# A change to a kernel

A Trainium2 kernel in raw Bass. Each change is traced through the code before it is run; then its result is given, and at the end why.

## The inputs

From the reference program:

~~~python
D_MODEL = 1024
BATCH = 1
SEQ = 256
DEPTH = 1
CHUNK = 64
EPS = 1e-6
GLA_HEADS = 4
GLA_DK = 64
GLA_DV = 128
GLA_GATE_RANK = 16
GLA_GATE_TAU = 16.0
GLA_GATE_BIAS_INIT = 2.0
ATT_HEADS = 8
ATT_DH = 64
N_BACK_CHUNKS = 8
BAND_CHUNKS = N_BACK_CHUNKS + 1
REL_CLIP = 256
MASK_VALUE = -1e30
N_EXPERTS = 32
TOP_K = 4
D_FF = D_MODEL
SWIGLU_ALPHA = 1.702
SWIGLU_LIMIT = 7.0
MOE_BLOCK = 256
GLA_QK_W = GLA_HEADS * GLA_DK
GLA_V_W = GLA_HEADS * GLA_DV
ATT_W = ATT_HEADS * ATT_DH
MIX_W = GLA_V_W + ATT_W
IN_SIZES = (GLA_QK_W, GLA_QK_W, GLA_V_W, GLA_GATE_RANK, GLA_V_W, ATT_W, ATT_W, ATT_W)
IN_W = sum(IN_SIZES)
IN_SPLITS = [int(s) for s in np.cumsum(IN_SIZES)[:-1]]
kernel_name = "hybrid_gla_bandattn_moe_block"
_drawn_inputs = setup_inputs
def setup_inputs(seed: int = 0) -> dict:
    key = jax.random.key(seed)
    ks = jax.random.split(key, 17)
    f32 = jnp.float32
    L, D = DEPTH, D_MODEL
    nrm = lambda k, shape, s: jax.random.normal(k, shape, f32) * s
    return {
        "x": nrm(ks[0], (BATCH, SEQ, D), 1.0),
        "norm1_g": 1.0 + nrm(ks[1], (L, D), 0.02),
        "w_in": nrm(ks[2], (L, D, IN_W), D ** -0.5),
        "gla_gate_up": nrm(ks[3], (L, GLA_GATE_RANK, GLA_QK_W), GLA_GATE_RANK ** -0.5),
        "gla_gate_bias": GLA_GATE_BIAS_INIT + nrm(ks[4], (L, GLA_QK_W), 0.1),
        "gla_norm_g": 1.0 + nrm(ks[5], (L, GLA_DV), 0.02),
        "q_norm_g": 1.0 + nrm(ks[6], (L, ATT_DH), 0.02),
        "k_norm_g": 1.0 + nrm(ks[7], (L, ATT_DH), 0.02),
        "rel_bias": nrm(ks[8], (L, ATT_HEADS, 2 * REL_CLIP + 1), 0.3),
        "w_out": nrm(ks[9], (L, MIX_W, D), MIX_W ** -0.5),
        "norm2_g": 1.0 + nrm(ks[10], (L, D), 0.02),
        "router_w": nrm(ks[11], (L, D, N_EXPERTS), D ** -0.5),
        "router_b": nrm(ks[12], (L, N_EXPERTS), 0.01),
        "moe_w_in": nrm(ks[13], (L, N_EXPERTS, D, 2 * D_FF), D ** -0.5),
        "moe_b_in": nrm(ks[14], (L, N_EXPERTS, 2 * D_FF), 0.01),
        "moe_w_out": nrm(ks[15], (L, N_EXPERTS, D_FF, D), D_FF ** -0.5),
        "moe_b_out": nrm(ks[16], (L, N_EXPERTS, D), 0.01),
    }
def setup_inputs(seed=0):
    import zlib
    import numpy as np
    out = dict(_drawn_inputs(seed))
    spreads = {}
    factors = {'q_norm_g': 3.012,
     'k_norm_g': 8.0,
     'moe_b_in': 8.0,
     'moe_b_out': 8.0,
     'gla_norm_g': 2.912,
     'router_b': 2.815}
    for name, (base, spread) in spreads.items():
        noise = np.random.default_rng([zlib.crc32(name.encode()), seed]).standard_normal(out[name].shape)
        drawn = base * np.exp(spread * noise) if base else spread * noise
        out[name] = __import__('jax').numpy.asarray(drawn.astype(out[name].dtype))
    for name, factor in factors.items():
        out[name] = (out[name] * factor).astype(out[name].dtype)
    return out
~~~

## The kernel

This version passes the check below. Parts that the changes do not touch are left out, as marked.

~~~python
import math
from contextlib import ExitStack
import concourse.bass as bass
from concourse import mybir
P = 128
D = 1024
S = 256
T = S // P
CHUNK = 64
NCH = S // CHUNK
KD = D // P
EPS = 1e-6
# ... lines 13 to 16 left out
NE, TOPK, F = 32, 4, 1024
ALPHA, LIMIT = 1.702, 7.0
SIG_LIMIT = 1.0 / (1.0 + math.exp(-ALPHA * LIMIT))
GROUP = 512
# ... lines 21 to 32 left out
SPARE_F = 2048
ROWS_IN, ROWS_OUT = 2, 4
CHUNK_F = ROWS_IN * 2 * F
RING = 8
IN_CHUNKS = 2 * KD // ROWS_IN
JOB_CHUNKS = IN_CHUNKS + 2 * KD // ROWS_OUT
ITER_CHUNKS = PAIRS * JOB_CHUNKS
PLACES = {0: 4, 1: 5, 2: 6, 3: 7, 4: 8, 5: 0, 6: 1, 7: 9, 8: 2, 9: 3, 10: 10,
          11: 4, 12: 5, 13: 6, 14: 7, 15: 8, 16: 0, 17: 1, 18: 2, 19: 3, 20: 4, 21: 5, 22: 6, 23: 7}
# ... lines 42 to 48 stand in the diff
PIECES.update({2 * JOB_CHUNKS - 2: 4, 2 * JOB_CHUNKS - 1: 4})
F32 = mybir.dt.float32
F32R = mybir.dt.float32r
BF16 = mybir.dt.bfloat16
I32 = mybir.dt.int32
U32 = mybir.dt.uint32
ALU = mybir.AluOpType
ACT = mybir.ActivationFunctionType
AX = mybir.AxisListType.X
def build(nc, x, norm1_g, w_in, gla_gate_up, gla_gate_bias, gla_norm_g, q_norm_g, k_norm_g,
          rel_bias, w_out, norm2_g, router_w, router_b, moe_w_in, moe_b_in, moe_w_out,
          moe_b_out, out):
    with ExitStack() as ctx:
        def sb(name, shape, dt=F32):
            return ctx.enter_context(nc.sbuf_tensor(name, shape, dt))
        def sem(name):
            return ctx.enter_context(nc.semaphore(name))
        with nc.sbuf_tensor("below_area", [P, RING * CHUNK_F + T * D], F32):
            with nc.sbuf_tensor("mix_parts", [P, 15104], F32R) as mix_parts:
                mixes = mix_parts[:, :]
        with nc.sbuf_tensor("below_acc", [P, RING * CHUNK_F], F32):
            with nc.sbuf_tensor("acc_place", [P, CHUNK_F], F32) as acc_place:
# ... lines 71 to 73 left out
        ring = sb("ring", [P, RING, CHUNK_F])
        acc = sb("acc", [P, T, D])
        area = sb("area", [P, 15104])
# ... lines 77 to 90 left out
        gains = sb("gains", [P, 19 + KD])
        w_router = sb("w_router", [P, KD, NE])
# ... lines 93 to 103 left out
        def part(base, off, *dims):
            n = 1
            for d in dims:
                n *= d
            v = base[:, off:off + n]
            if len(dims) == 1:
                return v
            names = "abc"[:len(dims)]
            return v.rearrange("p (%s) -> p %s" % (" ".join(names), " ".join(names)),
                               **{c: d for c, d in zip(names, dims)})
        def split_part(off, *dims):
            return part(parts, off, *dims)
        hT_high, hT_low = (split_part(i * KD * S, KD, S) for i in range(2))
        w_high = [split_part(2 * KD * S + i * 2 * GROUP, 2, GROUP) for i in range(SPLITS)]
        w_low = [split_part(2 * KD * S + (SPLITS + i) * 2 * GROUP, 2, GROUP) for i in range(SPLITS)]
        hT = part(area, 0, KD, S)
        mixT = hT
        proj = part(area, 2048, T, 6 * GROUP)
        proj_parts = mixes[:, 2048:2048 + T * 6 * GROUP]
        o = 8192
        gla_qT = part(area, o, 2, S)
        log_a = part(area, o + 512, T, S)
        decay_tok = part(area, o + 1024, T, S)
        k_dec = part(area, o + 1536, T, S)
        state = part(area, o + 2048, NCH, 2, S)
        x_squares = part(area, 2048, T, D)
        gla_o = part(area, o + 4096, T, GROUP)
        out_gate = part(area, o + 5120, T, GROUP)
        lrT = part(area, o + 6144, S)
        w_lr = part(area, o + 6400, KD, 32)
        gate_up = part(area, o + 4096, S)
        gate_bias = part(area, o + 4352, S)
        z = part(area, o + 4608, T, S)
        params = part(area, o + 6784, P)
        row_gains = area[32:36, o + 6656:o + 6912]
# ... lines 139 to 147 left out
        bias_raw = part(spare, 5 * SPARE_F, D)
        bias_staged = [part(area, o + 5632, D // 2).bitcast(BF16), part(spare, 5 * SPARE_F + D, D // 2).bitcast(BF16),
                       part(area, o + 5120, D // 2).bitcast(BF16)]
        w_buf = [part(spare, (12 + 2 * (PLACE[g] % 2)) * SPARE_F, KD, GROUP) for g in range(6)]
        w_out_half = [part(spare, (14 - 2 * i) * SPARE_F, KD // 2, D) for i in range(2)]
        proj_cols = [(t * 6 + 2 * i) * GROUP for t in range(T) for i in range(3)]
        mix_high = [part(proj_parts, proj_cols[i % SPLITS], 2, GROUP) for i in range(8)]
        mix_low = [part(proj_parts, proj_cols[3 + i % SPLITS], 2, GROUP) for i in range(8)]
        mix_high[6], mix_low[6] = part(mixes, 1024, 2, GROUP), part(mixes, o + 1024, 2, GROUP)
# ... lines 157 to 162 stand in the diff
        y_high, y_low = part(mixes, 7168, 2, GROUP), part(mixes, 8192, 2, GROUP)
        act_t = part(area, 8192, 2, GROUP)
        x1 = [part(area, at, T, GROUP) for at in (2048, 5120)]
        x1T = [part(area, at, KD, P) for at in (7168, 9216)]
        logits_T = part(area, 4096, S)
        xeT = [part(area, at, KD, P) for at in (4096, 9216)]
        squares2 = [part(area, at, GROUP // 2).bitcast(BF16) for at in (14464, 14464, 14720, 4352)]
        gather_high, gather_low = part(mixes, 14464, S), part(mixes, 14720, S)
        pick = [part(area, 3072 + 256 * i, T, P) for i in range(PAIRS)]
        pick_gated = [part(area, 3584 + 256 * i, T, P) for i in range(PAIRS)]
        bias_pick = [part(area, 14336 + 64 * i, 64).bitcast(BF16) for i in range(PAIRS)]
        onehot = part(area, 14464, T * TOPK, NE)
        gated_hot = part(area, 14720, T * TOPK, NE)
        route_tmp = part(area, 14976, T, NE)
        bank = [ctx.enter_context(nc.psum_tensor(f"bank{i}", [P, 512], F32)) for i in range(8)]
        g1_in, g1_turned, g1_ready = map(sem, ("g1_in", "g1_turned", "g1_ready"))
        x_in0, params_in, small_in, rel_in, bias_in = map(sem, ("x_in0", "params_in", "small_in", "rel_in", "bias_in"))
        x_in = [x_in0, sem("x_in1")]
        out_stored = sem("out_stored")
        w_first_full = [sem(f"w_first_full{i}") for i in range(4)]
        w_in_full = [None] + [sem(f"w_in_full{g}") for g in range(1, 6)]
# ... lines 184 to 194 stand in the diff
        params_turned, gains_ready = map(sem, ("params_turned", "gains_ready"))
        hT_psum, hT_written, hT_high_ready, hT_low_ready = map(
            sem, ("hT_psum", "hT_written", "hT_high_ready", "hT_low_ready"))
        w_high_ready, w_low_ready, units_used = map(sem, ("w_high_ready", "w_low_ready", "units_used"))
        proj_ready = sem("proj_ready")
        lr_psum, lr_ready, z_psum, z_ready, abs_z, log_ready = map(sem, ("lr_psum", "lr_ready", "z_psum", "z_ready", "abs_z", "log_ready"))
        qk_squared, qk_summed, qk_root, qk_normed = map(sem, ("qk_squared", "qk_summed", "qk_root", "qk_normed"))
        qkT_psum, qkT_ready = map(sem, ("qkT_psum", "qkT_ready"))
        score_psum, score_ready, max_ready, exp_ready, prob_ready = map(
            sem, ("score_psum", "score_ready", "max_ready", "exp_ready", "prob_ready"))
        glaq_psum, glaq_ready = map(sem, ("glaq_psum", "glaq_ready"))
        rev_psum, rev_exp, kdec_ready = map(sem, ("rev_psum", "rev_exp", "kdec_ready"))
        probT_psum, probT_ready, probT_dve = map(sem, ("probT_psum", "probT_ready", "probT_dve"))
        u_psum, state_ready = map(sem, ("u_psum", "state_ready"))
        att_psum, att_ready = map(sem, ("att_psum", "att_ready"))
        gate_sig, gla_psum, gla_squared, gla_summed, gla_root, gla_normed = map(
            sem, ("gate_sig", "gla_psum", "gla_squared", "gla_summed", "gla_root", "gla_normed"))
        glaT_psum, glaT_ready = map(sem, ("glaT_psum", "glaT_ready"))
        mix_psum, x1_ready, rows_used, first_pick_ready = map(sem, ("mix_psum", "x1_ready", "rows_used", "first_pick_ready"))
        sq2, root2, rstd2 = map(sem, ("sq2", "root2", "rstd2"))
        mix_high_ready, mix_low_ready, mix_units_used = map(sem, ("mix_high_ready", "mix_low_ready", "mix_units_used"))
        att_low_ready, gla_low_ready, gate_applied = map(sem, ("att_low_ready", "gla_low_ready", "gate_applied"))
        sq2_bias, logitT_psum, logitT_ready = map(sem, ("sq2_bias", "logitT_psum", "logitT_ready"))
        x1T_psum, x1T_act, x1T_dve, logit_psum, top_ready, top_expd = map(
            sem, ("x1T_psum", "x1T_act", "x1T_dve", "logit_psum", "top_ready", "top_expd"))
        mask_ready, rank_psum, count_psum, slots_ready, flags_ready = map(
            sem, ("mask_ready", "rank_psum", "count_psum", "slots_ready", "flags_ready"))
        gated_ready, bias_pick_ready = map(sem, ("gated_ready", "bias_pick_ready"))
        chunks_used, route_ready, pack_psum, pack_ready, hidden_psum = map(
            sem, ("chunks_used", "route_ready", "pack_psum", "pack_ready", "hidden_psum"))
        lin_clipped, sig_ready, gate_ready, hidden_ready = map(
            sem, ("lin_clipped", "sig_ready", "gate_ready", "hidden_ready"))
        hiddenT_psum, hiddenT_ready, gatherT_psum, gatherT_ready = map(
            sem, ("hiddenT_psum", "hiddenT_ready", "gatherT_psum", "gatherT_ready"))
        y_psum, y_ready, comb_psum, comb_added = map(sem, ("y_psum", "y_ready", "comb_psum", "comb_added"))
        y_low_ready, gather_low_ready = map(sem, ("y_low_ready", "gather_low_ready"))
        G1, G2, GN, GQ, GK, G2ROW = 0, KD, 2 * KD, 2 * KD + 1, 2 * KD + 2, 2 * KD + 3
        block = ctx.enter_context(nc.Block())
        MIX_UNITS = ((2, 0), (2, 1), (3, 0), (3, 1), (0, 0), (1, 0), (0, 1), (1, 1))
# ... lines 234 to 239 stand in the diff
            return isinstance(it, int) and it < PLACED_ITERS
        def slot_of_chunk(c):
            return (c + 5) % RING
        def flag_column(quad, rnd):
            return (rnd - 1) * ITERS + quad
        def all_rounds(eng, run, last=None, more=None):
# ... lines 246 to 276 left out
        def _(sp):
# ... lines 278 to 283 left out
            def fill(buf, full, quad, c, piece=None, pieces=1):
                job, r = divmod(c, JOB_CHUNKS)
                if r < IN_CHUNKS:
                    k, e = divmod(r, 2)
                    rows = slice(k * ROWS_IN * P, (k + 1) * ROWS_IN * P)
                    src = moe_w_in[0, bass.ds(quad * EPI + 2 * job + e, 1), rows, :]
                    src = src.rearrange("a (p b) f -> p a (b f)", b=ROWS_IN)
                else:
                    k, e = divmod(r - IN_CHUNKS, 2)
                    rows = slice(k * ROWS_OUT * P, (k + 1) * ROWS_OUT * P)
                    src = moe_w_out[0, bass.ds(quad * EPI + 2 * job + e, 1), rows, :]
                    src = src.rearrange("a (p b) d -> p a (b d)", b=ROWS_OUT)
                if piece is not None:
                    width = CHUNK_F // pieces
                    cols = slice(piece * width, (piece + 1) * width)
                    buf, src = buf[:, cols], src[:, :, cols]
                sp.dma_start(buf.rearrange("p (a f) -> p a f", a=1), src).then_inc(full, 16)
            def fill_ring(slot, quad, c):
                fill(ring[:, slot, :], ring_full[slot], quad, c)
            def fill_piece(slot, quad, c, i):
                fill(ring[:, slot, :], ring_full[slot] if i == PIECES[c] - 1 else piece_full[c][i], quad, c, i,
                     PIECES[c])
# ... lines 306 to 312 stand in the diff
                c = GROUP_COL[0]
                sp.dma_start(w_buf[0][:, 2 * i:2 * i + 2, :],
                             w_in[0, 2 * i * P:2 * (i + 1) * P, c:c + GROUP].rearrange("(k p) n -> p k n", p=P))\
                    .then_inc(w_first_full[i], 16)
            load_group(AK)
            sp.dma_start(params[8:16, :], norm2_g[0].rearrange("(k p) -> k p", p=P)).then_inc(params_in, 16)
            sp.dma_start(row_gains, norm2_g[0].rearrange("(k n) -> k n", k=4)).then_inc(params_in, 16)
# ... lines 320 to 334 left out
            for b in range(2):
                sp.dma_start(bias_raw[32 * b:32 * b + 32, :], moe_b_in[0, :, b * D:(b + 1) * D]).then_inc(bias_in, 16)
            sp.dma_start(bias_raw[64:96, :], moe_b_out[0]).then_inc(bias_in, 16)
# ... lines 338 to 342 left out
            load_group(GV)
            for t in range(T):
                keys = P * (t + 1)
                off = REL_CLIP + P * t - (keys - 1)
                sp.dma_start(rel[t], bass.AP(rel_bias.tensor, rel_bias.offset + off,
                                              [[1, P], [2 * REL_CLIP + 1, AH], [1, keys]])).then_inc(rel_in, 16)
# ... lines 349 to 355 stand in the diff
                                 bias_staged[i][32 * n:32 * n + 32, :]).then_inc(bias_placed, 16)
            sp.wait_ge(w_low_ready, 4 * UNITS)
            load_group(OG)
            sp.wait_ge(score_psum, 6)
            sp.wait_ge(score_ready, 6)
            fill_first(0)
# ... lines 362 to 368 left out
            sp.wait_ge(bias_placed, 16 * 9)
# ... lines 370 to 377 left out
            fill_first(2)
            sp.wait_ge(glaT_psum, 2)
            fill_first(4)
            sp.wait_ge(mix_low_ready, 8)
            fill_first(3)
            sp.wait_ge(x1_ready, 4)
            fill_first(10)
            sp.wait_ge(logitT_psum, 2)
            fill_first(7)
# ... lines 387 to 401 stand in the diff
                        last_in_place_used(n)
                        fill_first(n)
                        continue
                    slot = slot_of_chunk(c)
                    if static(it, ITERS - 1) and c in PIECES:
                        if c % 2 == 0:
                            sp.wait_ge(chunks_used, it * ITER_CHUNKS + c - RING + 2)
# ... lines 409 to 411 left out
                        continue
                    sp.wait_ge(chunks_used, it * ITER_CHUNKS + c - RING + 1)
                    fill_ring(slot, quad, c)
            def store(n):
                dh, t = divmod(n, 2)
                cols = slice(dh * GROUP, (dh + 1) * GROUP)
# ... lines 418 to 429 left out
        def _(pool):
# ... lines 431 to 437 left out
            pool.affine_select(out=ident[:, :], in_=ident[:, :], compare_op=ALU.not_equal, fill=1.0,
# ... lines 439 to 447 left out
            step(pool.affine_select(out=later[:, :], in_=ones[:, :], compare_op=ALU.is_gt, fill=0.0,
                                    base=0, pattern=[[-1, P]], channel_multiplier=1))
            step(pool.affine_select(out=area[:, o:o + P], in_=ones[:, :], compare_op=ALU.is_gt, fill=0.0,
                                    base=0, pattern=[[1, P]], channel_multiplier=-1))
            step(pool.tensor_copy(earlier[:, :], area[:, o:o + P]))
# ... lines 453 to 459 left out
                           allow_small_or_imprecise_dtypes=True))
            step(pool.iota(pair_first[:, :], [[2, NE // 2]], base=0, channel_multiplier=0,
                           allow_small_or_imprecise_dtypes=True))
            for i in range(3):
                step(pool.iota(expert_diff[32 * i:32 * i + 32, :], [[-1, 2], [0, 64]], base=0,
                               channel_multiplier=1, allow_small_or_imprecise_dtypes=True))
# ... lines 466 to 472 stand in the diff
            units = [0]
            def high_parts(count):
                for n in range(units[0], units[0] + count):
                    at, i = divmod(n, UNITS)
                    g = ORDER[at]
                    act.wait_ge(w_in_full[g] if at else w_first_full[i], 16)
                    if n >= SPLITS:
                        act.wait_ge(units_used, n - SPLITS + 1)
                    act.activation(w_high[n % SPLITS], w_buf[g][:, 2 * i:2 * i + 2, :], ACT.Copy)\
                        .then_inc(w_high_ready, 1)
                units[0] += count
            def hT_high_part(n):
                half, t = divmod(n, 2)
                act.wait_ge(hT_written, n + 1)
                act.activation(hT_high[:, 4 * half:4 * half + 4, t * P:(t + 1) * P],
                               hT[:, 4 * half:4 * half + 4, t * P:(t + 1) * P], ACT.Copy)\
# ... lines 489 to 493 left out
            def project_out(g):
                at = PLACE[g]
                act.wait_ge(units_used, UNITS * (at + 1))
                for t in range(T):
                    act.activation(proj[:, t, g * GROUP:(g + 1) * GROUP], bank[4 + 2 * (at % 2) + t][:, :],
                                   ACT.Copy, scale=stat[:, t:t + 1]).then_inc(proj_ready, 1)
# ... lines 500 to 510 left out
            def turned(n):
# ... lines 512 to 514 left out
                act.activation(dst[:, 2 * (n % 2):2 * (n % 2) + 2, :],
                               bank[(2, 3, 0, 1)[n]][:, :].rearrange("p (a b) -> p a b", a=2), ACT.Copy,
# ... lines 517 to 525 left out
            def probs_turned(n):
                act.wait_ge(probT_psum, n + 1)
                dst = probT[0][:, 4 * (n % 2):4 * (n % 2) + 4, P * (n // 2):P * (n // 2) + P]
                act.activation(dst, bank[4 + n % 2][:, :].rearrange("p (a b) -> p a b", a=4), ACT.Copy)\
                    .then_inc(probT_ready, 1)
            mix_units = [0]
            def mix_high_parts(count):
                for u in range(mix_units[0], mix_units[0] + count):
                    if u >= SPLITS:
                        act.wait_ge(mix_units_used, u - SPLITS + 1)
                    act.activation(mix_high[u], mix_weights(u), ACT.Copy).then_inc(mix_high_ready, 1)
                mix_units[0] += count
            def heads_mixed(n):
                act.wait_ge(att_psum, n + 1)
                act.activation(mixT_high[:, 4 + 2 * n:6 + 2 * n, :], bank[n][:, :].rearrange("p (a b) -> p a b", a=2),
                               ACT.Copy).then_inc(att_ready, 1)
# ... lines 542 to 558 left out
            act.activation(lrT, bank[0][:, 0:S], ACT.Copy).then_inc(lr_ready, 1)
            high_parts(1)
            squares(0)
            high_parts(1)
            roots(0)
            high_parts(1)
            act.wait_ge(z_ready, 1)
# ... lines 566 to 581 stand in the diff
            high_parts(1)
            act.wait_ge(abs_z, 2)
            act.wait_ge(consts_ready, 1)
            act.activation(decay_tok, k_dec, ACT.Ln, bias=ones[:, 0:1]).then_inc(abs_z, 1)
            project_out(GQK)
            high_parts(2)
            turned(2)
# ... lines 589 to 591 left out
            act.activation(gla_qT, bank[2][:, :].rearrange("p (a b) -> p a b", a=2), ACT.Copy,
# ... lines 593 to 610 left out
            act.wait_ge(bias_placed, 16 * 9)
# ... lines 612 to 638 left out
            for n in range(2):
                act.wait_ge(glaT_psum, n + 1)
                act.activation(mixT_high[:, 2 * n:2 * n + 2, :], bank[4 + n][:, :].rearrange("p (a b) -> p a b", a=2),
                               ACT.Copy, scale=gains[:, GN:GN + 1]).then_inc(glaT_ready, 1)
            mix_high_parts(2)
            def squares_of_x1(dh, t):
                act.wait_ge(x1_ready, 2 * t + dh + 1)
                if dh and t == 0:
                    act.wait_ge(sq2, 1)
                act.activation(squares2[2 * t + dh], x1[dh][:, t, :], ACT.Square,
                               accum_out=stat[:, 32 + 2 * dh + t:33 + 2 * dh + t]).then_inc(sq2, 1)
            def x1_turned(t, half):
                act.wait_ge(x1T_psum, 2 * t + half + 1)
                act.activation(x1T[t][:, 4 * half:4 * half + 4, :],
                               bank[2 + 2 * t + half][:, :].rearrange("p (a b) -> p a b", a=4), ACT.Copy).then_inc(x1T_act, 1)
# ... lines 654 to 668 left out
            act.activation(x1T[1][:, 6:8, :], bank[0][:, 0:256].rearrange("p (a b) -> p a b", a=2), ACT.Copy)\
# ... lines 670 to 675 left out
            def run(it, quad, rnd):
                for a in range(PAIRS):
# ... lines 678 to 682 left out
                    for hf in range(2):
                        act.wait_ge(hiddenT_psum, 2 * j + hf + 1)
                        act.activation(actT[:, 4 * hf:4 * hf + 4, :],
                                       bank[4 + hf][:, :].rearrange("p (a b) -> p a b", a=4), ACT.Copy)\
                            .then_inc(hiddenT_ready, 1)
                        if hf == 0:
                            act.wait_ge(gatherT_psum, j + 1)
                            act.activation(gather_high, bank[0][:, 0:S], ACT.Copy).then_inc(gatherT_ready, 1)
                    for dh in range(2):
                        act.wait_ge(y_psum, 2 * j + dh + 1)
                        act.activation(y_high[:, dh, :], bank[6 + dh][:, :], ACT.Copy).then_inc(y_ready, 1)
            all_rounds(act, run)
        @block.vector
        def _(dve):
# ... lines 697 to 702 left out
            dve.tensor_copy(gains[:, 0:KD], bank[6][:, 0:KD]).then_inc(g1_ready, 1)
# ... lines 704 to 714 left out
            def hT_quarter(n):
                half, t = divmod(n, 2)
                dve.wait_ge(hT_psum, n + 1)
                g = gains[:, G1 + 4 * half:G1 + 4 * half + 4].unsqueeze(2)
                dve.tensor_tensor(hT[:, 4 * half:4 * half + 4, t * P:(t + 1) * P],
                                  bank[2 * t + half][:, :].rearrange("p (c s) -> p c s", c=4),
                                  g.to_broadcast([P, 4, P]), ALU.mult).then_inc(hT_written, 1)
            def hT_low_part(n):
                half, t = divmod(n, 2)
                dve.wait_ge(hT_high_ready, n + 1)
                at = slice(4 * half, 4 * half + 4), slice(t * P, (t + 1) * P)
                dve.tensor_tensor(hT_low[:, at[0], at[1]], hT[:, at[0], at[1]], hT_high[:, at[0], at[1]],
                                  ALU.subtract).then_inc(hT_low_ready, 1)
            def sums(g):
                for t in range(T):
                    dve.wait_ge(qk_squared, 2 * g + t + 1)
                    dve.tensor_reduce(stat[:, 64 + 16 * g + 8 * t:72 + 16 * g + 8 * t],
                                      square[:, t * GROUP:(t + 1) * GROUP].rearrange("p (h d) -> p h d", h=AH),
                                      AX, ALU.add).then_inc(qk_summed, 1)
# ... lines 734 to 741 left out
            def add_bias(t):
                if t == 0:
                    for b in range(2):
                        dve.wait_ge(score_psum, b + 1)
                        dve.scalar_tensor_tensor(scores[0][:, b::2, :], bank[b][:, :].rearrange("p (a k) -> p a k", a=4),
                                                 ADH ** -0.5, rel[0][:, b::2, ::-1], ALU.mult, ALU.add)\
                            .then_inc(score_ready, 1)
                else:
                    for n in range(4):
                        b, half = n % 2, n // 2
                        dve.wait_ge(score_psum, 3 + n)
                        dve.scalar_tensor_tensor(scores[1][:, 4 * half + b:4 * half + b + 3:2, :],
                                                 bank[n][:, :].rearrange("p (a k) -> p a k", a=2),
                                                 ADH ** -0.5, rel[1][:, 4 * half + b:4 * half + b + 3:2, ::-1],
                                                 ALU.mult, ALU.add).then_inc(score_ready, 1)
# ... lines 757 to 790 left out
            dve.tensor_copy(gains[:, KD:G2ROW], bank[2][:, KD:G2ROW])
            dve.tensor_copy(gains[:, G2ROW:], bank[3][:, 0:KD]).then_inc(gains_ready, 1)
            low_parts(1)
            low_parts(1)
            sums(0)
            low_parts(1)
            normalise(0)
            dve.wait_ge(small_in, 16 * 8)
            dve.wait_ge(z_psum, 2)
            for t in range(T):
                ins = dve.scalar_tensor_tensor(z[:, t, :], bank[1][:, t * S:(t + 1) * S], stat[:, t:t + 1], gate_bias,
# ... lines 802 to 818 stand in the diff
                              gains[:, G2:G2 + KD].unsqueeze(2).to_broadcast([P, KD, NE]), ALU.mult)\
                .then_inc(router_scaled, 1)
            low_parts(1)
            dve.wait_ge(abs_z, 3)
            dve.wait_ge(z_ready, 1)
            dve.scalar_tensor_tensor(log_a, z, 0.0, decay_tok, ALU.min, ALU.subtract).then_inc(log_ready, 1)
            dve.wait_ge(rel_in, 32)
# ... lines 826 to 843 left out
            for n in range(NCH):
                t, c = divmod(n, 2)
                ub = bank[2 * c + t]
                for pr in range(2):
                    for b in range(2):
# ... lines 849 to 852 left out
                        else:
                            ins = dve.scalar_tensor_tensor(state[rows, n, pr, cols], state[rows, n - 1, pr, cols],
                                                           stat[rows, 24 + 4 * pr + n:25 + 4 * pr + n], u,
                                                           ALU.mult, ALU.add)
# ... lines 857 to 875 left out
            for t in range(T):
                dve.wait_ge(gla_squared, t + 1)
                dve.tensor_reduce(stat[:, 112 + 4 * t:116 + 4 * t],
                                  gla_square[:, t * GROUP:(t + 1) * GROUP].rearrange("p (h d) -> p h d", h=GH),
                                  AX, ALU.add).then_inc(gla_summed, 1)
# ... lines 881 to 898 left out
            def residual(dh, t):
                dve.wait_ge(mix_psum, 2 * t + dh + 1)
                dve.tensor_tensor(x1[dh][:, t, :], bank[(6, 7, 0, 1)[2 * t + dh]][:, :],
                                  acc[:, t, dh * GROUP:(dh + 1) * GROUP], ALU.add).then_inc(x1_ready, 1)
            def half_of_squares(t):
                dve.wait_ge(sq2, 2 * t + 1)
                dve.tensor_scalar(stat[:, 36 + t:37 + t], stat[:, 32 + t:33 + t], 1.0 / D, EPS, ALU.mult, ALU.add)\
# ... lines 906 to 912 left out
            def choose(t):
                dve.wait_ge(rstd2, t + 1)
                dve.wait_ge(logit_psum, t + 1)
                step(dve.scalar_tensor_tensor(route_tmp[:, t, :], bank[3 - t][:, S:S + NE], stat[:, t:t + 1],
                                              b_router[:, :], ALU.mult, ALU.add))
# ... lines 918 to 936 left out
            def place_in_slots(t):
                dve.scalar_tensor_tensor(slot_of[:, t, 0, :], bank[4 + t][:, 0:NE], 1.0, mask[:, t, :], ALU.add, ALU.mult)\
# ... lines 939 to 964 left out
            def later_slots():
                for r in range(1, ROUNDS):
                    ins = dve.tensor_scalar(slot_of[:, :, r, :], slot_of[:, :, 0, :], -1.0 * SLOTS * r, None, ALU.add)
# ... lines 968 to 978 left out
            def spread_gates():
                dve.wait_ge(top_expd, 2)
                step(dve.tensor_reduce(stat[:, 4:6], top_exp[:, :, :], AX, ALU.add))
# ... lines 982 to 988 left out
                for t in range(T):
                    ins = dve.tensor_reduce(gates[:, t, :], gated_hot[:, TOPK * t:TOPK * (t + 1), :].rearrange("p k e -> p e k"),
                                      AX, ALU.add)
# ... lines 992 to 1022 left out
            def low_results(j):
                dve.wait_ge(gatherT_ready, j + 1)
                dve.tensor_tensor(gather_low, bank[0][:, 0:S], gather_high, ALU.subtract).then_inc(gather_low_ready, 1)
                for dh in range(2):
                    dve.wait_ge(y_ready, 2 * j + dh + 1)
                    dve.tensor_tensor(y_low[:, dh, :], bank[6 + dh][:, :], y_high[:, dh, :], ALU.subtract)\
                        .then_inc(y_low_ready, 1)
            def combine(j):
                for n in range(4):
                    dh, t = divmod(n, 2)
                    dve.wait_ge(comb_psum, 4 * j + n + 1)
                    v = acc[:, t, dh * GROUP:(dh + 1) * GROUP]
                    so_far = x1[dh][:, t, :] if static(j, 0) else v
                    dve.tensor_tensor(v, bank[4 + n][:, :], so_far, ALU.add).then_inc(comb_added, 1)
            def run(it, quad, rnd):
                j = it * PAIRS
                first = static(it, 0)
# ... lines 1040 to 1060 left out
                if not static(it, ITERS - 1):
# ... lines 1062 to 1070 left out
        def _(pe):
# ... lines 1072 to 1076 left out
            pe.transpose(bank[6][:, 0:KD], params[0:KD, :], ident[0:KD, 0:KD]).then_inc(g1_turned, 1)
            keep_warm(3)
            for half in range(2):
                for t in range(T):
                    pe.wait_ge(x_in[t], 16)
                    for k in range(4 * half, 4 * half + 4):
                        ins = pe.transpose(bank[2 * t + half][:, (k % 4) * P:(k % 4 + 1) * P],
# ... lines 1084 to 1086 left out
            def project(g, between):
# ... lines 1088 to 1090 left out
                for i in range(UNITS):
# ... lines 1092 to 1094 left out
                    for t in range(T):
                        if at == 0:
                            pe.wait_ge(hT_low_ready, 2 * (i // 2) + t + 1)
                        for kk in range(2):
                            k = 2 * i + kk
                            for h, w in ((hT_high, high), (hT_high, low), (hT_low, high)):
                                ins = pe.matmul(bank[4 + 2 * (at % 2) + t][:, :], h[:, k, t * P:(t + 1) * P], w[:, kk, :],
                                                start=(k == 0 and w is high and h is hT_high),
                                                stop=(k == KD - 1 and h is hT_low))
# ... lines 1104 to 1106 left out
            def low_rank():
                pe.wait_ge(small_in, 16 * 8)
                pe.wait_ge(hT_written, 4)
                for k in range(KD):
# ... lines 1111 to 1114 left out
            def turn_params():
                pe.wait_ge(params_in, 16 * 7)
                pe.transpose(bank[2][:, 0:19], params[0:19, :], ident[0:19, 0:19])
                for b in range(ROWS_IN):
                    ins = pe.transpose(bank[3][:, b:KD:ROWS_IN], row_gains[:, b::ROWS_IN], ident[32:36, 32:36])
# ... lines 1120 to 1156 left out
            def score(t):
# ... lines 1158 to 1163 left out
                for half in range(1 if t == 0 else 2):
                    width = 4 if t == 0 else 2
                    for i in range(width):
                        pr = half * width + i
                        for b in range(2):
                            rows = slice(64 * b, 64 * b + 64)
                            ins = pe.matmul(bank[2 * half + b][:, i * keys:(i + 1) * keys],
# ... lines 1171 to 1239 left out
            def mix_passes(u, t, rows):
                pair, dh = MIX_UNITS[u]
                for kk in rows:
                    k = 2 * pair + kk
                    for m, w in ((mixT_high, mix_high[u]), (mixT_high, mix_low[u]), (mixT_low, mix_high[u])):
                        ins = pe.matmul(bank[(6, 7, 0, 1)[2 * t + dh]][:, :], m[:, k, t * P:(t + 1) * P], w[:, kk, :],
# ... lines 1246 to 1258 left out
            def turn_x1(t, half):
                pe.wait_ge(x1_ready, 2 * t + half + 1)
                for k in range(4):
                    into = bank[0][:, (k - 2) * P:(k - 1) * P] if t and half and k > 1 else \
                        bank[2 + 2 * t + half][:, k * P:(k + 1) * P]
                    ins = pe.transpose(into, x1[half][:, t, k * P:(k + 1) * P], ident[:, :])
                ins.then_inc(x1T_psum, 1)
            def logits(t, half):
                for i in range(4):
                    k = 4 * half + i
                    ins = pe.matmul(bank[(6, 2)[t]][32 * i:32 * i + 32, 0:P], w_router[:, k, :], x1T[t][:, k, :],
                                    start=(half == 0), stop=(half == 1), skip_group_check=True)
                if half:
# ... lines 1272 to 1279 left out
            def pack_first(t, columns):
                for c in columns:
                    rows, b = divmod(c, ROWS_IN)
                    at = (rows % 2) * ROWS_IN * P + b
                    ins = pe.matmul(bank[6 + c // 4][:, (c % 4) * P:(c % 4 + 1) * P],
                                    x1[rows // 2][:, t, at:at + ROWS_IN * P - 1:ROWS_IN], pick[0][:, t, :],
# ... lines 1286 to 1324 left out
            pe.wait_ge(bias_placed, 16 * 9)
# ... lines 1326 to 1338 left out
            pack_first(0, range(6, KD))
            def pack(j, a, first):
# ... lines 1341 to 1343 left out
                for c in range(KD):
                    rows, b = divmod(c, ROWS_IN)
                    at = (rows % 2) * ROWS_IN * P + b
                    for t in range(T):
                        ins = pe.matmul(bank[6 + c // 4][:, (c % 4) * P:(c % 4 + 1) * P],
                                        x1[rows // 2][:, t, at:at + ROWS_IN * P - 1:ROWS_IN], pick[a][:, t, :],
                                        start=(t == 0), stop=(t == T - 1))
                        if a == 1 and c == 0 and t == 0:
                            ins.then_inc(chunks_used, 1)
                    if c % 4 == 3:
                        ins.then_inc(pack_psum, 1)
            def chunk(it, c):
                return places[PLACES[it * ITER_CHUNKS + c]] if placed(it) else ring[:, slot_of_chunk(c), :]
# ... lines 1357 to 1363 stand in the diff
                pieces = PIECES[c] if static(it, ITERS - 1) and c in PIECES else 1
                if b * pieces % count:
                    return
                i = b * pieces // count
                if i < pieces - 1:
                    pe.wait_ge(piece_full[c][i], 32 if i == 0 and c in IN_HALVES else 16)
                else:
                    arrived(it, c)
            def arrived(it, c):
                if placed(it):
                    n = it * ITER_CHUNKS + c
                    pe.wait_ge(place_full[PLACES[n]], 16 * [PLACES[m] for m in range(n + 1)].count(PLACES[n]))
                    return
                slot = slot_of_chunk(c)
                fills = c // RING + 1 + FIRST_FILLS[slot] - PLACED_ITERS * (ITER_CHUNKS // RING)
                pe.wait_ge(ring_full[slot], it * (16 * (ITER_CHUNKS // RING)) + 16 * fills)
            def up(it, j, a, first):
                if first:
                    pe.wait_ge(route_ready, 1)
                    pack_first(1, range(KD))
# ... lines 1384 to 1389 left out
                for k in range(KD):
                    if k % (KD // 2) == 0:
                        pe.wait_ge(pack_ready, 2 * j + 1 + 2 * k // KD)
                    rows, b = divmod(k, ROWS_IN)
                    c = a * JOB_CHUNKS + 2 * rows
                    for e in range(2):
                        row_arrived(it, c + e, b, ROWS_IN)
                    for n in (0, 2, 1, 3):
                        for e in range(2):
                            f = b * 2 * F + n * GROUP
                            ins = pe.matmul(bank[n][64 * e:64 * e + 64, :], xeT[a][:, k, 64 * e:64 * e + 64],
                                            chunk(it, c + e)[:, f:f + GROUP],
# ... lines 1402 to 1408 stand in the diff
            def turn(j, a, hf):
                pe.wait_ge(hidden_ready, 2 * j + hf + 1)
                for i in range(4):
                    ins = pe.transpose(bank[4 + hf][:, i * P:(i + 1) * P], act_t[:, hf, i::ROWS_OUT], ident[:, :])
                    if a == 1 and hf == 0 and i == 0:
                        ins.then_inc(chunks_used, 1)
# ... lines 1415 to 1420 left out
            def out_bias(j, a):
# ... lines 1422 to 1424 left out
                for dh in range(2):
                    c0 = 2 * D + dh * GROUP
                    pe.matmul(bank[6 + dh][:, :], bias_pick[a], bias_parts[:, c0:c0 + GROUP],
                              start=True, stop=False, skip_group_check=True)
            def down(it, j, a, first):
                def slice_of(k, dh):
                    rows, b = divmod(k, ROWS_OUT)
# ... lines 1432 to 1440 stand in the diff
                        ins.then_inc(y_psum, 1)
                for k in range(KD):
                    rows, b = divmod(k, ROWS_OUT)
                    if b == 0:
                        pe.wait_ge(hiddenT_ready, 2 * j + 1 + rows)
                    if k == 2:
                        turn(j, a, 1)
                    for e in range(2):
                        row_arrived(it, a * JOB_CHUNKS + IN_CHUNKS + 2 * rows + e, b, ROWS_OUT)
                    for dh in range(2):
                        slice_of(k, dh)
            def spread(j):
                pe.wait_ge(gatherT_ready, j + 1)
                pe.wait_ge(gather_low_ready, j + 1)
                for dh in range(2):
                    pe.wait_ge(y_low_ready if dh else y_ready, 2 * j + 1 + dh)
                    for t in range(T):
                        tokens = slice(t * P, (t + 1) * P)
                        ins = pe.matmul(bank[4 + 2 * dh + t][:, :], gather_high[:, tokens], y_high[:, dh, :],
                                        start=True, stop=False)
                        if dh == 0 and t == 0:
                            ins.then_inc(chunks_used, 1)
                        pe.matmul(bank[4 + 2 * dh + t][:, :], gather_low[:, tokens], y_high[:, dh, :],
                                  start=False, stop=False)
                        pe.wait_ge(y_low_ready, 2 * j + 1 + dh)
                        pe.matmul(bank[4 + 2 * dh + t][:, :], gather_high[:, tokens], y_low[:, dh, :],
                                  start=False, stop=True).then_inc(comb_psum, 1)
            def run(it, quad, rnd):
                first = static(it, 0)
# ... lines 1470 to 1508 left out
~~~

## The check

Each version is built for the chip and then run in the instruction-level simulator with its race detector on. The run must end, and the outputs must be finite and agree with the reference within bounds. A version can fail by a data race, a semaphore race, a deadlock, NaN or inf, wrong values, a read of memory that it has not written, or a refusal by the build. The simulator fills memory that was never written with NaN and refuses most reads of bytes that still belong to an earlier tile.

## Change 1, to the kernel above

~~~diff
--- before.py
+++ after.py
@@ -42,7 +42,9 @@
 PLACED_ITERS = 2
 PLACES.update({n: (8, 0, 1, 2, 3, 4, 5, 6, 7)[(n - ITER_CHUNKS) % 9] for n in range(ITER_CHUNKS, PLACED_ITERS * ITER_CHUNKS)})
 PREFETCHED = 11
-IN_HALVES = (JOB_CHUNKS + IN_CHUNKS + 1, JOB_CHUNKS + IN_CHUNKS + 2, JOB_CHUNKS + IN_CHUNKS + 3)
+EARLY_HALVES = (11, 12)
+IN_HALVES = EARLY_HALVES + (18, 19, 21, 22, 23)
+HALF_PLACED = 21
 AREA_LATE, AREA_LAST, ACC_PLACE = RING, RING + 1, RING + 2
 FIRST_FILLS = [list(PLACES.values()).count(s) for s in range(RING)]
 PIECES = {c: 2 for c in range(JOB_CHUNKS + IN_CHUNKS - 4, 2 * JOB_CHUNKS - 2)}
@@ -157,6 +159,7 @@
         mixT_high = part(mixes, 0, KD, S)
         mixT_low = part(mixes, o, KD, S)
         places = [ring[:, s, :] for s in range(RING)] + [part(area, 10240, CHUNK_F), part(area, 6144, CHUNK_F), over_acc]
+        half_place = part(area, 0, CHUNK_F // 2)
         sig = part(area, 6144, 2, GROUP)
         actT = part(area, 6144, KD, P)
         lin_c = part(area, 7168, 2, GROUP)
@@ -184,11 +187,11 @@
         w_out_full = [sem(f"w_out_full{b}") for b in range(2)]
         ring_full = [sem(f"ring_full{s}") for s in range(RING)]
         place_full = ring_full + [sem("area_late_full"), sem("area_last_full"), sem("acc_place_full")]
+        early_half_full = {c: sem(f"early_half_full{c}") for c in EARLY_HALVES}
         piece_full = {c: [sem(f"piece_full{c}_{i}") for i in range(PIECES[c] - 1)] for c in PIECES}
         result_ready = sem("result_ready")
         pool_step, ident_ready, consts_ready, pads_ready = map(sem, ("pool_step", "ident_ready", "consts_ready", "pads_ready"))
-        bias_one, bias_high, bias_rest, bias_mid, bias_split, bias_placed = map(
-            sem, ("bias_one", "bias_high", "bias_rest", "bias_mid", "bias_split", "bias_placed"))
+        bias_step, bias_placed = map(sem, ("bias_step", "bias_placed"))
         vec_step = sem("vec_step")
         sq1, root1, rstd1 = map(sem, ("sq1", "root1", "rstd1"))
         router_scaled = sem("router_scaled")
@@ -234,6 +237,8 @@
         def mix_weights(u):
             pair, dh = MIX_UNITS[u]
             return w_out_half[pair // 2][:, 2 * (pair % 2):2 * (pair % 2) + 2, dh * GROUP:(dh + 1) * GROUP]
+        def half_full(c):
+            return early_half_full[c] if c in EARLY_HALVES else piece_full[c][0]
         def static(it, n):
             return isinstance(it, int) and it == n
         def placed(it):
@@ -306,7 +311,8 @@
             def fill_first(c):
                 fill(places[PLACES[c]], place_full[PLACES[c]], c // ITER_CHUNKS, c % ITER_CHUNKS)
             def fill_half(c, half):
-                fill(places[PLACES[c]], place_full[PLACES[c]] if half else piece_full[c][0], 0, c, half, 2)
+                place = half_place if c == HALF_PLACED and half == 0 else places[PLACES[c]]
+                fill(place, place_full[PLACES[c]] if half else half_full(c), 0, c, half, 2)
             def last_in_place_used(c):
                 sp.wait_ge(chunks_used, max(n for n in range(c) if PLACES[n] == PLACES[c]) + 1)
             for i in range(4):
@@ -349,7 +355,7 @@
             sp.wait_ge(w_low_ready, 3 * UNITS)
             load_group(AV)
             sp.wait_ge(consts_ready, 1)
-            sp.wait_ge(bias_split, 1)
+            sp.wait_ge(bias_step, 5)
             for i in range(3):
                 for n in range(3):
                     sp.dma_start(bias_parts[32 * i:32 * i + 32, n * D:(n + 1) * D],
@@ -387,15 +393,33 @@
             def run(it, quad, rnd):
                 for c in range(PREFETCHED if static(it, 0) else 0, ITER_CHUNKS):
                     if static(it, 0) and c in IN_HALVES:
-                        if c == IN_HALVES[1]:
-                            continue
-                        both = IN_HALVES[:2] if c == IN_HALVES[0] else IN_HALVES[2:]
-                        sp.wait_ge(rows_used, 1 if c == IN_HALVES[0] else 2)
-                        for n in both:
-                            fill_half(n, 0)
-                        last_in_place_used(both[-1])
-                        for n in both:
-                            fill_half(n, 1)
+                        if c == 11:
+                            sp.wait_ge(rows_used, 1)
+                            fill_half(11, 0)
+                            fill_half(12, 0)
+                            last_in_place_used(12)
+                            fill_half(11, 1)
+                            fill_half(12, 1)
+                        elif c == 18:
+                            sp.wait_ge(rows_used, 2)
+                            fill_half(18, 0)
+                            fill_half(19, 0)
+                            last_in_place_used(19)
+                            fill_half(18, 1)
+                            fill_half(19, 1)
+                            sp.wait_ge(chunks_used, 10 + 1)
+                            fill_half(21, 0)
+                        elif c == 22:
+                            sp.wait_ge(rows_used, 3)
+                            fill_half(22, 0)
+                            last_in_place_used(22)
+                            fill_half(21, 1)
+                            fill_half(22, 1)
+                        elif c == 23:
+                            sp.wait_ge(rows_used, 4)
+                            fill_half(23, 0)
+                            last_in_place_used(23)
+                            fill_half(23, 1)
                         continue
                     if placed(it):
                         n = it * ITER_CHUNKS + c
@@ -466,7 +490,7 @@
             step(pool.memset(expert_diff[96:128, :], -5.0))
             pool.memset(bias_parts[96:128, :], 0.0).then_inc(consts_ready, 1)
             pool.wait_ge(bias_in, 48)
-            pool.tensor_scalar(bias_raw[32:64, :], bias_raw[32:64, :], 1.0, None, ALU.add).then_inc(bias_one, 1)
+            pool.tensor_scalar(bias_raw[32:64, :], bias_raw[32:64, :], 1.0, None, ALU.add).then_inc(bias_step, 1)
         @block.scalar
         def _(act):
             act.dma_start(params[0:8, :], norm1_g[0].rearrange("(k p) -> k p", p=P)).then_inc(g1_in, 16)
@@ -566,16 +590,16 @@
             act.activation(decay_tok, z, ACT.Abs).then_inc(abs_z, 1)
             project_out(AK)
             high_parts(1)
-            act.wait_ge(bias_one, 1)
-            act.activation(bias_staged[2][0:96, :], bias_raw[0:96, :], ACT.Copy).then_inc(bias_high, 1)
+            act.wait_ge(bias_step, 1)
+            act.activation(bias_staged[2][0:96, :], bias_raw[0:96, :], ACT.Copy).then_inc(bias_step, 1)
             high_parts(1)
             squares(1)
             act.wait_ge(gains_ready, 1)
             turned(0)
             turned(1)
             high_parts(1)
-            act.wait_ge(bias_rest, 1)
-            act.activation(bias_staged[1][0:96, :], bias_raw[0:96, :], ACT.Copy).then_inc(bias_mid, 1)
+            act.wait_ge(bias_step, 3)
+            act.activation(bias_staged[1][0:96, :], bias_raw[0:96, :], ACT.Copy).then_inc(bias_step, 1)
             roots(1)
             act.wait_ge(abs_z, 1)
             act.activation(k_dec, decay_tok, ACT.Exp, scale=-1.0).then_inc(abs_z, 1)
@@ -802,17 +826,17 @@
                                                ALU.mult, ALU.add)
             ins.then_inc(z_ready, 1)
             low_parts(2)
-            dve.wait_ge(bias_high, 1)
+            dve.wait_ge(bias_step, 2)
             dve.tensor_tensor(bias_raw[0:96, :], bias_raw[0:96, :], bias_staged[2][0:96, :], ALU.subtract)\
-                .then_inc(bias_rest, 1)
+                .then_inc(bias_step, 1)
             low_parts(1)
             sums(1)
             low_parts(1)
             normalise(1)
-            dve.wait_ge(bias_rest, 1)
-            dve.wait_ge(bias_mid, 1)
+            dve.wait_ge(bias_step, 3)
+            dve.wait_ge(bias_step, 4)
             dve.tensor_tensor(bias_staged[0][0:96, :], bias_raw[0:96, :], bias_staged[1][0:96, :], ALU.subtract)\
-                .then_inc(bias_split, 1)
+                .then_inc(bias_step, 1)
             low_parts(1)
             dve.wait_ge(gains_ready, 1)
             dve.tensor_tensor(w_router[:, :, :], w_router[:, :, :],
@@ -1357,7 +1381,7 @@
             def row_arrived(it, c, b, count):
                 if static(it, 0) and c in IN_HALVES:
                     if b == 0:
-                        pe.wait_ge(piece_full[c][0], 16)
+                        pe.wait_ge(half_full(c), 16)
                     elif b == count // 2:
                         arrived(it, c)
                     return
@@ -1402,7 +1426,7 @@
                                             start=False, stop=(k == KD - 1), skip_group_check=True)
                             if b == ROWS_IN - 1 and n == 3 and (e == 0 or k < KD - 1):
                                 ins.then_inc(chunks_used, 1)
-                            if static(it, 0) and a == 1 and k in (0, ROWS_IN) and n == 3 and e == 1:
+                            if static(it, 0) and (a == 1 and k in (0, ROWS_IN) or k == 0) and n == 3 and e == 1:
                                 ins.then_inc(rows_used, 1)
                         if k == KD - 1:
                             ins.then_inc(hidden_psum, 1)
@@ -1432,9 +1456,13 @@
                     c = a * JOB_CHUNKS + IN_CHUNKS + 2 * rows
                     for e in range(2):
                         f = b * D + dh * GROUP
+                        in_half = static(it, 0) and c + e == HALF_PLACED and b < ROWS_OUT // 2
+                        weights = half_place if in_half else chunk(it, c + e)
                         ins = pe.matmul(bank[6 + dh][64 * e:64 * e + 64, :], actT[:, k, 64 * e:64 * e + 64],
-                                        chunk(it, c + e)[:, f:f + GROUP], start=False, stop=(k == KD - 1),
+                                        weights[:, f:f + GROUP], start=False, stop=(k == KD - 1),
                                         skip_group_check=True)
+                        if static(it, 0) and a == 0 and k == 1 and dh == 1 and e == 1:
+                            ins.then_inc(rows_used, 1)
                         if b == ROWS_OUT - 1 and dh == 1 and (e == 0 or k < KD - 1):
                             ins.then_inc(chunks_used, 1)
                     if k == KD - 1:
~~~

### Trace

1. Hunks in order.
 - Constants: EARLY_HALVES (11, 12), IN_HALVES now 11, 12, 18, 19, 21, 22, 23, HALF_PLACED 21.
 - New view `half_place`, area columns 0 to 2047, F32.
 - Two new semaphores `early_half_full`. Five bias semaphores (`bias_one` to `bias_split`) become one `bias_step`.
 - `half_full(c)` is a new helper, and `fill_half` uses it and may write to `half_place`.
 - SP waits `bias_step` 5 before its bias copies.
 - The SP run has new half-fill branches at c = 11, 18, 22, 23.
 - Pool, Act and DVE bias instructions increment and wait on `bias_step`.
 - `row_arrived` waits `half_full(c)`.
 - `rows_used` gains an increment in `up` (a=0, k=0) and one in `down` (a=0, k=1).
 - `down` reads `half_place` for the first half of chunk 21.

2. Numbers. IN_CHUNKS = 2*8/2 = 8 and JOB_CHUNKS = 8 + 4 = 12. With two pairs ITER_CHUNKS is 24, which agrees with the PLACES table. PE takes chunks 0-7 (up 0), 8-11 (down 0), 12-19 (up 1), 20-23 (down 1). `last_in_place_used` counts `chunks_used` in that same order. CHUNK_F = 4096, so a half is 2048 columns: one row of an input chunk, two rows of an output chunk.

3. Is `bias_step` met by the wrong increment? Pool makes it 1. Act waits 1, copies into `bias_staged[2]`, makes 2. DVE waits 2, subtracts, makes 3. Act waits 3, makes 4. DVE waits 3 and 4, makes 5. SP waits 5. Each increment sits behind a wait for the preceding value, so the k-th increment has only one possible source on any schedule. DVE's wait for 3 may see 4, but 4 can only follow 3. DVE's read of its own `bias_raw` result is covered by a real completion wait. All uses of the removed names in the diff are converted.

4. `rows_used` values. In `up` the condition `(a == 1 and k in (0, ROWS_IN) or k == 0) and n == 3 and e == 1` gives one increment at a=0 k=0, then at a=1 k=0 and k=2. The loop over n is (0, 2, 1, 3), so n=3, e=1 is the last matmul of a row. `down` adds one at a=0, k=1, dh=1, e=1, the last matmul of row 1. Sequence: 1 after row 0 of chunks 0, 1; 2 after rows 0, 1 of chunks 8, 9; 3 after row 0 of chunks 12, 13; 4 after row 0 of chunks 14, 15. The Trainium skill's TensorE page states that matmuls start and end in program order, so the count covers all earlier reads. None of these matmuls also carries `chunks_used`, which needs b=1 in up or b=3 in down.

5. Chunks 11, 12 (places 4, 5, formerly chunks 0, 1). SP waits `rows_used` 1 and writes columns 0-2047 while PE reads only 2048-4095. `last_in_place_used(12)` finds n=1, so it waits for 2, then the second halves go in. Closed.

6. Chunks 18, 19 (places 2, 3, formerly 8, 9). `rows_used` 2 frees columns 0-2047 of both, since rows 0, 1 are k=0, 1. The second halves wait for `chunks_used` 10, that is chunks 8 and 9 ended.

7. Chunk 21's first half in `half_place`. Who else holds area 0-2047? The layout `acc_place` lies at RING*CHUNK_F, where `acc` begins. `acc` is 2048 columns wide, so a 4096-column place there covers `acc` and area 0-2047. Place 10 (`over_acc`, whose definition is left out) thus appears to share these bytes with chunk 10. SP waits `chunks_used` 10 + 1; the eleventh increment is chunk 10's own, on k=7, dh=1, e=0, its last read. Earlier hT and mixT_high uses end before `fill_first(10)`, which follows `x1_ready` 4. Printed later users of area start at 2048 (x1) and up, among them 3072 (pick), 4096 (xeT) and 6144. Iteration 1 uses places 0 to 8 only. `combine` writes `acc`, outside these columns.

8. Does the read of `half_place` index it properly? in_half holds for a=1, rows=0, e=1, b=0, 1; f = b*1024 + dh*512, ending at most at 2048. For b=2, 3 it reads place 5 at 2048-4095, which `fill_half(21, 1)` fills. `fill` slices `buf[:, 0:2048]` of a 2048-wide view: legal, and F32 like the other places.

9. Chunks 21-23. At c=22 `rows_used` 3 frees columns 0-2047 of place 6 (chunk 13's row 0). `last_in_place_used(22)` waits 14, so chunks 12 and 13 are both ended before the second halves of 21 and 22. At c=23, `rows_used` 4 frees row 0 of chunk 14 in place 7, and the wait for 15 covers the rest.

10. DMA counts. Place 5: chunk 1 gives 16, the half of 12 gives 32, the half of 21 gives 48, and `arrived` asks 16 times 1, 2, 3. Place 4: chunks 0, 11, 20 similarly. The first halves go to separate semaphores: `early_half_full` for 11, 12, `piece_full[c][0]` for the rest. PIECES covers 16-23, so these exist for 18, 19. Do 18 and 19 spoil the last iteration? There `32 if i == 0 and c in IN_HALVES` now asks 32 for them too, which is 16 from iteration 0 plus 16. Chunks 11, 12 are not in PIECES and never reach that line. An earlier transfer on each semaphore is consumed by PE before the next is issued, so no partial counts mix, the hazard the skill's DMA page warns of.

11. Deadlock? SP after 12 fills 13-17 on `chunks_used` 3 to 7. Then 18 needs down 0 k=1, for which chunks 0-9 are prefetched. The wait for 11 needs chunk 10, prefetched; chunk 11 has been issued. c=20 waits 12, with chunk 11's final increment deferred onto a later PE instruction; the run order is left out, but a full fill of 20 waited for this same value in the earlier version. c=22 needs chunks 12, 13; c=23 needs 14, 15; all are issued already. c=12, 19, 21 do nothing but continue, as their blocks handled them.

12. Weighing. The riskiest new access is the DMA of chunk 21's first half into area 0-2047 over chunk 10's second half, closed by `sp.wait_ge(chunks_used, 10 + 1)`. The merged semaphore is strictly chained. Semaphores fall by two in total. What remains is only the unprinted users of those area columns. The forecast is a pass.

Verdict before the run: it passes the check (chance of passing: 85 in 100).

### Result

The version passed the check. It also gave the right result on a Trainium2 chip.

## Why change 1 passed

A near version failed with a data race:

~~~text
RaceCondition: Single-core race (core 0)
WRITE(area) without proper synchronization with prior op WRITE(acc_place) that updates acc_place_full to 16, but this WRITE only waited on acc_place_full >= 0. Both are SDMA packets (numbered per (queue, engine) ring, over the whole run, in the order their producers registered them): prior is packets on HWDGE queue of SP (qSPDynamicHW) engines 0,1,2,3,4,5,6,7,8,9,10,11,12,13,14,15 (#51 on engine 0); current is packets on HWDGE queue of SP (qSPDynamicHW) engines 0,1,2,3,4,5,6,7,8,9,10,11,12,13,14,15 (#53 on engine 0): same ring (engine 0), but no packet from #51 up to (not including) #53 carrie [cut]
[cut]
~~~

From that version to this one (the hunks that bear on the fault; 6 others are left out):

~~~diff
--- before.py
+++ after.py
@@ -43,6 +43,7 @@
 PLACES.update({n: (8, 0, 1, 2, 3, 4, 5, 6, 7)[(n - ITER_CHUNKS) % 9] for n in range(ITER_CHUNKS, PLACED_ITERS * ITER_CHUNKS)})
 PREFETCHED = 11
-IN_HALVES = (11, 18, 19, 21, 22, 23)
-HALF_PLACED = (11, 21)
+EARLY_HALVES = (11, 12)
+IN_HALVES = EARLY_HALVES + (18, 19, 21, 22, 23)
+HALF_PLACED = 21
 AREA_LATE, AREA_LAST, ACC_PLACE = RING, RING + 1, RING + 2
 FIRST_FILLS = [list(PLACES.values()).count(s) for s in range(RING)]
@@ -311,5 +312,5 @@
                 fill(places[PLACES[c]], place_full[PLACES[c]], c // ITER_CHUNKS, c % ITER_CHUNKS)
             def fill_half(c, half):
-                place = half_place if c in HALF_PLACED and half == 0 else places[PLACES[c]]
+                place = half_place if c == HALF_PLACED and half == 0 else places[PLACES[c]]
                 fill(place, place_full[PLACES[c]] if half else half_full(c), 0, c, half, 2)
             def last_in_place_used(c):
@@ -390,10 +391,16 @@
             sp.wait_ge(logitT_psum, 2)
             fill_first(7)
-            fill_half(11, 0)
             def run(it, quad, rnd):
                 for c in range(PREFETCHED if static(it, 0) else 0, ITER_CHUNKS):
                     if static(it, 0) and c in IN_HALVES:
-                        if c == 18:
+                        if c == 11:
                             sp.wait_ge(rows_used, 1)
+                            fill_half(11, 0)
+                            fill_half(12, 0)
+                            last_in_place_used(12)
+                            fill_half(11, 1)
+                            fill_half(12, 1)
+                        elif c == 18:
+                            sp.wait_ge(rows_used, 2)
                             fill_half(18, 0)
                             fill_half(19, 0)
@@ -401,5 +408,5 @@
                             fill_half(18, 1)
                             fill_half(19, 1)
-                            sp.wait_ge(rows_used, 2)
+                            sp.wait_ge(chunks_used, 10 + 1)
                             fill_half(21, 0)
                         elif c == 22:
~~~

The tightest place is `half_place = part(area, 0, CHUNK_F // 2)`. The scratch layout starts `acc_place` where `acc` starts, and a 4096-column place there runs past the 2048 columns of `acc` into area 0 to 2047. So the half place shares its bytes with the second half of chunk 10's place.

Here only chunk 21 uses it, and `sp.wait_ge(chunks_used, 10 + 1)` precedes `fill_half(21, 0)`. The eleventh increment sits on chunk 10's last matmul (k=7, dh=1, e=0). PE reached that matmul only after chunk 10 had landed, so both the earlier DMA write and its reads are over.

The near version listed chunk 11 in `HALF_PLACED` too and issued `fill_half(11, 0)` straight after `fill_first(10)` and `fill_first(7)`, with no wait on chunk 10. The message names that pair: WRITE(area) against WRITE(acc_place), `acc_place_full` waited only to 0, packets #53 and #51. Chunk 7's fill between them fits the numbering.

The deciding rule, from the skill's DMA page and the message, is that two DMAs on one queue are not ordered in their writes by the queue; a wait for the earlier one's completion semaphore orders them. In this version chunk 11's half goes to its own place after `rows_used` 1.

The trace in hindsight. The forecast was right. Step 7 decided it: it derived that chunk 10's place overlaps area 0 to 2047 and closed the reuse with `chunks_used` 11, the pair the near run reports. The recounts hold: waits of 2, 10, 14 and 15 for the second halves, 16, 32 and 48 on place 5, and 32 on `piece_full` for chunks 18 and 19. Step 7 inferred `over_acc` from the scratch layout because its definition is left out; the message supports the overlap. Step 11 leaned on the unprinted run order for chunk 20's wait, and step 12 left unprinted users of those columns open. The passing run settles both for the simulator.

To carry over. When a DMA target is laid over an existing buffer, work out from the allocation offsets which other named tensors share its bytes, and require a wait proving the earlier DMA into them has landed and been read; a shared issuing queue does not order the two writes.
